# A change to a kernel

A Trainium2 kernel in raw Bass. Each change is traced through the code before it is run; then its result is given, and at the end why.

## The inputs

From the reference program:

~~~python
D_MODEL = 1024
BATCH = 1
SEQ = 512
DEPTH = 2
DEC_BATCH = 1
DEC_SEQ = 64
PAST_LEN = 256
CHUNK = 64
Q_BLOCK = 128
N_EVEN = (DEPTH + 1) // 2
N_ODD = DEPTH // 2
DEEP_ALPHA = (2.0 * DEPTH) ** 0.25
DEEP_BETA = (8.0 * DEPTH) ** -0.25
EPS = 1e-6
D_FF = 2816
GDN_H = 4
GDN_DK = 128
GDN_DV = 128
GDN_CONV = 4
GDN_QKV = GDN_H * (2 * GDN_DK + GDN_DV)
MLA_H = 4
MLA_NOPE = 128
MLA_ROPE = 64
MLA_V = 128
MLA_Q_LORA = 256
MLA_KV_LORA = 128
MLA_SCALE = (MLA_NOPE + MLA_ROPE) ** -0.5
ROPE_THETA = 10000.0
OFF_Z = GDN_QKV
OFF_B = OFF_Z + GDN_H * GDN_DV
OFF_A = OFF_B + GDN_H
OFF_QA = OFF_A + GDN_H
OFF_KVA = OFF_QA + MLA_Q_LORA
IN_COLS = OFF_KVA + MLA_KV_LORA + MLA_ROPE
MIX_OUT = GDN_H * GDN_DV + MLA_H * MLA_V
S5_M = 16
S5_G = D_MODEL // S5_M
S5_P = 64
kernel_name = 'hybrid_streaming_gdn_mla_s5'
~~~

The reference program's inputs, by name, type and shape:

~~~text
x_prompt: float32 [1, 512, 1024]
x_sample: float32 [1, 64, 1024]
c_prompt: float32 [1, 1024]
c_sample: float32 [1, 1024]
cache_mla_latent: float32 [1, 1, 256, 128]
cache_mla_krope: float32 [1, 1, 256, 64]
state_gdn: float32 [1, 1, 4, 128, 128]
state_gdn_conv: float32 [1, 1, 3, 1536]
state_s5_re: float32 [1, 1, 64, 64]
state_s5_im: float32 [1, 1, 64, 64]
w_ada: float32 [2, 1024, 9216]
b_ada: float32 [2, 9216]
ln_g: float32 [2, 3, 1024]
ln_b: float32 [2, 3, 1024]
w_ff_in: float32 [2, 2, 1024, 5632]
w_ff_out: float32 [2, 2, 2816, 1024]
w_mix_in: float32 [1, 1024, 2504]
gdn_conv_w: float32 [1, 4, 1536]
gdn_a_log: float32 [1, 4]
gdn_dt_bias: float32 [1, 4]
gdn_norm_w: float32 [1, 128]
mla_q_norm: float32 [1, 256]
mla_w_q_b: float32 [1, 256, 768]
mla_kv_norm: float32 [1, 128]
mla_w_kv_b: float32 [1, 128, 1024]
w_mix_out: float32 [1, 1024, 1024]
s5_lambda_re: float32 [1, 64, 64]
s5_lambda_im: float32 [1, 64, 64]
s5_log_dt: float32 [1, 64]
s5_b_re: float32 [1, 64, 64, 16]
s5_b_im: float32 [1, 64, 64, 16]
s5_c_re: float32 [1, 64, 16, 64]
s5_c_im: float32 [1, 64, 16, 64]
s5_d: float32 [1, 1024]
s5_w_glu: float32 [1, 1024, 1024]
s5_w_out: float32 [1, 1024, 1024]
~~~

## The kernel

This version passes the check below. Parts that the changes do not touch are left out, as marked.

~~~python
from contextlib import ExitStack
import numpy as np
import concourse.bass as bass
from concourse import mybir
F32 = mybir.dt.float32
F32R = mybir.dt.float32r
ALU = mybir.AluOpType
ACT = mybir.ActivationFunctionType
AX = mybir.AxisListType
P = 128
D = 1024
KD = D // P
SEQ, DEC = 512, 64
TOKENS = SEQ + DEC
HALF = TOKENS // 2
# ... lines 16 to 18 left out
ALPHA = (2.0 * 2) ** 0.25
EPS = 1e-6
# ... lines 21 to 24 left out
SQ = 4
# ... lines 26 to 41 left out
MLA_SCALE = float((128 + 64) ** -0.5)
C_EPS = 0
# ... lines 44 to 49 left out
C_RNS = C_ALOG + 1
C_RNB = C_RNS + 1
C_OEPS = C_RNB + 1
C_HPI = C_OEPS + 1
C_LNS = C_HPI + 1
C_LNB = C_LNS + 1
NCOLS = C_LNB + 1
# ... lines 57 to 69 left out
class Chain:
    def __init__(self, eng, sem):
        self.eng, self.sem, self.n = eng, sem, 0
    def step(self, ins):
        self.n += 1
        ins.then_inc(self.sem, 1)
        self.eng.wait_ge(self.sem, self.n)
def trunk(nc, i, o):
    stack = ExitStack()
    sem = lambda name: stack.enter_context(nc.semaphore(name))
# ... lines 80 to 106 left out
    ident = re("ident", [P, P])
    mean_w = re("mean_w", [P, P])
# ... lines 109 to 116 left out
    cols = re("cols", [P, NCOLS])
# ... lines 118 to 120 left out
    c_act = rt("c_act", [P, 2, D])
    ada_w = rt("ada_w", [P, 2, 2, D])
    ada_out = rt("ada_out", [P, 2, D])
    uf = nc.alloc_sbuf_tensor_at("uf", [P, KD, TOKENS], F32, offset=A0)
    u_f32 = nc.alloc_sbuf_tensor_at("u_f32", [P, KD, TOKENS], F32, offset=U0 + KD * TOKENS * 4)
    def ln_scratch(n, at):
        hi = A0 + at * TOKENS * 4
        lo = hi + HS * TOKENS * 4
        return (nc.alloc_sbuf_tensor_at(f"sq{n}", [P, SQ, HALF], F32, offset=hi),
                nc.alloc_sbuf_tensor_at(f"ln_std{n}", [P, 2, HALF], F32, offset=lo),
                nc.alloc_sbuf_tensor_at(f"ln_rstd{n}", [P, 2, HALF], F32, offset=lo + TOKENS * 4))
    ln_tail = ln_scratch("_tail", SEGS[1][1])
    ln_front = (nc.alloc_sbuf_tensor_at("sq_front", [P, SQ, HALF], F32, offset=A0),
                nc.alloc_sbuf_tensor_at("ln_std_front", [P, 2, HALF], F32, offset=A0 + 2 * TOKENS * 4),
                nc.alloc_sbuf_tensor_at("ln_rstd_front", [P, 2, HALF], F32, offset=A0 + 3 * TOKENS * 4))
    def ln_tiles(n):
        return ln_front if n == 4 else ln_tail
# ... lines 138 to 142 left out
    ada_w1 = nc.alloc_sbuf_tensor_at("ada_w1", [P, KD, D], F32, offset=A0)
    ps = nc.alloc_psum_tensor("ps", [P, 8, 512], F32)
    def pair(n, width=HALF):
        return ps[:, 2 * n:2 * n + 2, 0:width]
    s_in = sem("conditioning_loaded")
    s_in2 = sem("conditioning_loaded_again")
    s_cst = sem("constants_loaded")
    s_w0 = [sem(f"first_modulation_weights_{n}") for n in range(4)]
    s_w1 = [sem(f"second_modulation_weights_{n}") for n in range(4)]
    s_ada_w = [sem(f"modulation_weights_{n}") for n in range(2)]
    s_ada_c = sem("conditioning_ready")
    s_late = sem("late_constants_loaded")
    s_ada_t = sem("modulation_tile_summed")
    s_mod0 = sem("first_modulation_row_summed")
    s_mod1 = sem("second_modulation_row_summed")
    s_raw = [sem(f"weight_block_loaded_{n}") for n in range(NS)]
    s_whi = sem("weight_hi_ready")
    s_wlo = sem("weight_lo_ready")
    s_blk = sem("block_product_done")
    s_bh = sem("first_half_product_done")
    s_ra = sem("first_half_residual_ready")
    s_evac = sem("block_banks_free")
    s_sg = sem("silu_ready")
    s_hh = sem("hidden_hi_ready")
    s_hl = sem("hidden_ready")
    s_ts = sem("ln_tile_sum_ready")
    s_mean = sem("ln_mean_ready")
    s_cen = sem("ln_centred")
# ... lines 171 to 176 stand in the diff
    s_sv = sem("u_scales_ready")
    s_uhi = sem("u_hi_ready")
    s_up = sem("u_ready")
    s_x = sem("x_ready")
    s_dve = sem("vector_step")
    s_act = sem("scalar_step")
    s_out = sem("outputs_stored")
    first = {}
    n = 0
    for name, count in STREAM:
        first[name] = n
        n += count
    n_blocks = n
    done = lambda name: first[name] + dict(STREAM)[name]
    WIDTH = []
    for name, count in STREAM:
        w_ = (SEGS[int(name[-1])][1] * P if name[:3] == "out" else KD * P if name in ("mix_out", "s5_out") else BLOCK)
        WIDTH += [1536, 1024] if name == "mla" else [w_] * count
    def stream_load(sp, name, src):
        for b in range(dict(STREAM)[name]):
            g = first[name] + b
            if g >= NS:
                sp.wait_ge(s_blk, g - NS + 1)
            sp.dma_start(w_raw[:, g % NS, 0:WIDTH[g]], src(b)).then_inc(s_raw[g % NS], 16)
    def split_hi(act, g):
# ... lines 202 to 205 left out
    def split_lo(dve, g):
        if g >= n_blocks:
            return
        dve.wait_ge(s_raw[g % NS], 16 * (g // NS + 1))
        dve.wait_ge(s_whi, g + 1)
        dve.tensor_tensor(w_lo[:, g % NS, 0:WIDTH[g]], w_raw[:, g % NS, 0:WIDTH[g]],
                          w_hi[:, g % NS, 0:WIDTH[g]].bitcast(F32), ALU.subtract).then_inc(s_wlo, 1)
# ... lines 213 to 223 left out
    def weights(g, tiles, kk):
        return [w[:, g % NS, 0:kk * tiles * P].rearrange("p (k m c) -> p k m c", k=kk, m=tiles) for w in (w_hi, w_lo)]
    def keep_warm(pe, bank_, count):
        w = w_hi[:, first["mla"] % NS, :]
# ... lines 228 to 231 left out
    def product(pe, name, b, tiles, kk, mov_hi, mov_lo, ready=None):
        g, hi, lo = first[name] + b, tile_of(mov_hi), tile_of(mov_lo)
        wh, wl = weights(g, tiles, kk)
        pe.wait_ge(s_wlo, g + 1)
        if g >= 2:
            pe.wait_ge(s_evac, g - 1)
        for m_ in range(tiles):
            for k in range(kk):
                if ready is not None and m_ == 0:
                    ready(k)
                mm = three(pe, pair(2 * (b % 2) + m_), wh[:, k, m_, :], wl[:, k, m_, :],
                           halves(hi(k)), halves(lo(k)), k == 0, k == kk - 1)
        mm.then_inc(s_blk, 1)
    def half_step(pe, g, b, tiles, kk, hi, lo, a, k):
        wh, wl = weights(g, tiles, kk)
        for m_ in range(tiles):
            mm = three_half(pe, pair(2 * (b % 2) + m_)[:, a, :], wh[:, k, m_, :], wl[:, k, m_, :],
                            halves(hi(k))[:, a, :], halves(lo(k))[:, a, :], k == 0, k == kk - 1)
        return mm
    def head(pe, name, n):
        g, hi, lo = first[name], tile_of(u_hi), tile_of(u_lo)
        pe.wait_ge(s_wlo, g + 1)
        if n:
            pe.wait_ge(s_ra, 2 * n)
        for k in range(KD):
            wait_u_half(pe, n, 0, k)
            half_step(pe, g, 0, 2, KD, hi, lo, 0, k)
            if n and k == 1:
                late_mean(pe, n - 1, 1)
        if n:
# ... lines 262 to 267 stand in the diff
                if b == 0:
                    wait_u_half(pe, n, 1, k)
                mm = half_step(pe, g + b, b, 2, KD, hi, lo, 1, k)
            mm.then_inc(s_blk, 1)
    def tail(pe, name, n, kk, mov_hi, mov_lo):
        g, hi, lo = first[name] + KD - 2, tile_of(mov_hi), tile_of(mov_lo)
        for b in range(2):
            pe.wait_ge(s_wlo, g + b + 1)
            pe.wait_ge(s_evac, g + b - 1)
            if b:
                mean_of_sum(pe, n, 1)
            for k in range(kk):
                mm = half_step(pe, g + b, b, 1, kk, hi, lo, 0, k)
# ... lines 281 to 293 stand in the diff
        for b in range(KD - 2):
            product(pe, name, b, 1, kk, mov_hi, mov_lo, ready if b == 0 else None)
        tail(pe, name, n, kk, mov_hi, mov_lo)
    def ffn_sync(sp, f):
        for s, (j0, n) in enumerate(SEGS):
            win, wout = i["w_in"][f], i[f"w_out{s}"][f]
            stream_load(sp, f"in{f}{s}", lambda b: win[j0 + b, :, :])
            stream_load(sp, f"out{f}{s}", lambda b: wout[b, :, :])
    def ffn_tensor(pe, f):
        n_ln = (0, 2, 3, 5)[f]
        for s, (j0, n) in enumerate(SEGS):
            name = f"in{f}{s}"
            if s == 0:
                head(pe, name, n_ln)
            for b in range(0 if s else 2, n):
                product(pe, name, b, 2, KD, u_hi, u_lo)
            h0 = FT * f + j0
            hidden = lambda k: pe.wait_ge(s_hl, h0 + (n - 2 if k == 0 else n)) if k in (0, n - 2) else None
            if s == 0:
                for b in range(KD):
                    product(pe, f"out{f}{s}", b, 1, n, h_hi, h_lo, hidden if b == 0 else None)
            else:
                out_tensor(pe, f"out{f}{s}", n_ln, n, h_hi, h_lo, hidden)
    def ffn_scalar(act, f):
        for s, (j0, n) in enumerate(SEGS):
            g0 = first[f"in{f}{s}"]
            for b in range(n):
                split_hi(act, g0 + b + 2)
                act.wait_ge(s_blk, g0 + b + 1)
                act.activation(halves(sg[:, b % 2, :]), pair(2 * (b % 2)), ACT.Silu).then_inc(s_sg, 1)
            g1 = first[f"out{f}{s}"]
# ... lines 325 to 330 left out
    def ffn_vector(dve, f):
        site = (0, 2, 3, 5)[f]
        stages = s5_parameter_stages_vector(dve) if f == 2 else {}
        for s, (j0, n) in enumerate(SEGS):
            g0, h0 = first[f"in{f}{s}"], FT * f + j0
            for b in range(n):
                split_lo(dve, g0 + b + 2)
                dve.wait_ge(s_sg, h0 + b + 1)
                dve.tensor_tensor(halves(hf[:, b % 2, :]), pair(2 * (b % 2) + 1), halves(sg[:, b % 2, :]),
# ... lines 340 to 350 left out
            if s == 0:
                gate_vector(dve, site)
                for b in range(KD):
                    split_lo(dve, first[f"out{f}0"] + b + 2)
# ... lines 355 to 360 left out
    def residual_part(dve, site, b, lo, hi, st):
        a = lo // HALF
        return dve.scalar_tensor_tensor(out=x[:, b, lo:hi], in0=pair(2 * (b % 2))[:, a, lo - a * HALF:hi - a * HALF],
                                        scalar=res_gate[:, site, b, st:st + 1], in1=x[:, b, lo:hi], op0=ALU.mult,
                                        op1=ALU.add)
    def residual(dve, name, site, b):
        dve.wait_ge(s_blk, first[name] + b + 1)
        residual_part(dve, site, b, 0, HALF, 0)
        residual_second_half(dve, site, b)
    def residual_second_half(dve, site, b):
        residual_part(dve, site, b, HALF, SEQ, 0)
        residual_part(dve, site, b, SEQ, TOKENS, 1).then_inc(s_evac, 1)
    def out_vector(dve, name, n, stages={}):
        g1 = first[name]
        for b in range(KD - 2):
            split_lo(dve, g1 + b + 2)
            residual(dve, name, n, b)
            if b in stages:
                stages[b]()
        ln_vector(dve, name, n)
    def half(t, k, a):
        return t[:, k, a * HALF:a * HALF + HALF]
    SUM_STEPS = KD - 2
    def mean_of_sum(pe, n, a):
        pe.wait_ge(s_ts, SUM_STEPS * n + (SUM_STEPS if a == 0 else SUM_STEPS - 1))
        pe.matmul(pair(1)[:, a, :], mean_w[:, :], tile_sum(n)[:, a * HALF:a * HALF + HALF], start=True, stop=False)
    def mean_tile(pe, k, a):
        return pe.matmul(pair(1)[:, a, :], mean_w[:, :], half(x, k, a), start=False, stop=k == KD - 1)
    def late_mean(pe, n, a):
        if a == 0:
            pe.wait_ge(s_ra, 2 * n + 2)
        else:
            pe.wait_ge(s_evac, done(LN_NAMES[n]))
        for k in range(KD - 1 if a == 0 else KD - 2, KD):
            m = mean_tile(pe, k, a)
        m.then_inc(s_mean, 1)
    def square_sums(pe, n, a):
# ... lines 398 to 405 stand in the diff
        g_next = done(name)
        sq, ln_std, _ = ln_tiles(n)
        for a in range(2):
            split_hi(act, g_next + a)
            for k in range(KD):
                act.wait_ge(s_cen, ln_count(n, a, k))
                if a or k >= SQ:
# ... lines 413 to 419 stand in the diff
            for k in range(KD):
                act.wait_ge(s_nrm, ln_count(n, a, k))
                act.activation(half(x, k, a), half(x, k, a), ACT.Identity, scale=ln_g[:, n, k:k + 1],
                               bias=ln_b[:, n, k:k + 1]).then_inc(s_x, 1)
    def u_full(n):
        return uf if n == 4 else u_f32
    def u_scalar(act, n, a, between={}):
        act.wait_ge(s_sv, n + 1)
        if n == 4:
            act.wait_ge(s_blk, done("out21"))
        lo, hi = (0, HALF) if a == 0 else (HALF, SEQ)
        for k in range(KD):
            if k in between:
                between[k]()
            if n:
                act.wait_ge(s_nrm, ln_count(n - 1, a, k))
            act.activation(u_full(n)[:, k, lo:hi], x[:, k, lo:hi], ACT.Identity, scale=u_scale[:, n, k, 0:1],
                           bias=u_shift[:, n, k, 0:1]).then_inc(s_uf, 1)
            if n != 4:
                wait_modulated(act, n, a, k)
                act.activation(half(u_hi, k, a), half(u_f32, k, a), ACT.Copy).then_inc(s_uhi, 1)
    def u_sample(dve, n, k):
        if n:
            dve.wait_ge(s_nrm, ln_count(n - 1, 1, k))
        dve.tensor_scalar(span(u_full(n)[:, k, :], 1), span(x[:, k, :], 1), u_scale[:, n, k, 1:2],
                          u_shift[:, n, k, 1:2], ALU.mult, ALU.add).then_inc(s_us, 1)
# ... lines 446 to 450 left out
    def u_gpsimd(pool, n):
        for a in range(2):
            for k in range(KD):
                pool.wait_ge(s_uhi, ln_count(nth(n), a, k))
                pool.tensor_tensor(half(u_lo, k, a), half(u_f32, k, a), half(u_hi, k, a).bitcast(F32),
                                   ALU.subtract).then_inc(s_up, 1)
    def sum_gpsimd(pool, n):
        for b in range(1, KD - 2):
            pool.wait_ge(s_evac, first[LN_NAMES[n]] + b + 1)
            if b >= 2:
                pool.wait_ge(s_ts, SUM_STEPS * n + b - 1)
            pool.tensor_tensor(tile_sum(n)[:, :], x[:, 0, :] if b == 1 else tile_sum(n)[:, :], x[:, b, :],
                               ALU.add).then_inc(s_ts, 1)
        pool.wait_ge(s_ra, 2 * n + 1)
        pool.wait_ge(s_ts, SUM_STEPS * n + SUM_STEPS - 1)
        pool.tensor_tensor(tile_sum(n)[:, 0:HALF], tile_sum(n)[:, 0:HALF], half(x, KD - 2, 0),
                           ALU.add).then_inc(s_ts, 1)
    def wait_u_half(eng, n, a, k):
        eng.wait_ge(s_up, ln_count(nth(n), a, k))
    def wait_u(eng, n):
        wait_u_half(eng, n, 1, KD - 1)
    def ln_vector(dve, name, n):
        g_next = done(name)
        ln_std, ln_rstd = ln_tiles(n)[1:]
        if n < NMOD - 1:
# ... lines 476 to 500 stand in the diff
            return
        u_sample(dve, n + 1, KD - 1)
        wait_modulated(dve, n + 1)
        dve.wait_ge(s_nrm, ln_count(n, 1, KD - 1))
        for k in range(KD):
            dve.tensor_scalar(x[:, k, :], x[:, k, :], ln_g[:, n, k:k + 1], ln_b[:, n, k:k + 1],
                              ALU.mult, ALU.add).then_inc(s_x, 1)
        dve.wait_ge(s_x, KD * (n + 1))
    def ada_product(dve, w, t, st, n):
        flat = mod[:, :, :, :].rearrange("p c k b -> p (c k) b")
        ts = slice(t, t + 1) if isinstance(t, int) else bass.ds(t, 1)
        return dve.scalar_tensor_tensor(out=ada_out[:, n % 2, :], in0=w, scalar=1.0, in1=c_act[:, st, :],
                                        op0=ALU.mult, op1=ALU.mult,
                                        accum_out=flat[:, ts, st:st + 1].rearrange("p a b -> p (a b)"))
    def ada_sync(sp):
        sp.dma_start(c_col[:, :, :], i["c_col"]).then_inc(s_in, 16)
        sp.dma_start(c_act[:, :, :], i["c"]).then_inc(s_in, 16)
        for j in range(4):
            sp.dma_start(ada_w0[:, 2 * j:2 * j + 2, :, :],
                         i["w_ada0"][:, 2 * j:2 * j + 2, :, :]).then_inc(s_w0[j], 16)
            sp.dma_start(ada_w1[:, 2 * j:2 * j + 2, :], i["w_ada"][:, 2 * j:2 * j + 2, :]).then_inc(s_w1[j], 16)
    def conditioning_scalar(act, loaded, again):
        act.wait_ge(loaded, 16 if again else 32)
        if not again:
            act.activation(c_col[:, :, :], c_col[:, :, :], ACT.Silu)
# ... lines 526 to 556 left out
    def with_bias(dve, c, src):
        bias = b_ada[:, c, :].rearrange("p (k b) -> p k b", b=1).broadcast_to([P, KD, 2])
        return dve.tensor_tensor(mod[:, c, :, :], src, bias, ALU.add)
# ... lines 560 to 573 left out
    def gate_vector(dve, n):
        dve.wait_ge(s_ada_t, 2 * KD * (3 * n + 1))
        chains["dve"].step(with_bias(dve, 3 * n + 2, mod[:, 3 * n + 2, :, :]))
        w = 1.0 if n % 3 == 1 else 0.5
        chains["dve"].step(dve.tensor_scalar(res_gate[:, n, :, :], mod[:, 3 * n + 2, :, :], 1.0, w / ALPHA,
                                             ALU.add, ALU.mult))
    def scale_vector(dve, n):
        link = chains["dve"].step
        shift, scale = mod[:, 3 * n, :, :], mod[:, 3 * n + 1, :, :]
# ... lines 583 to 585 left out
        link(with_bias(dve, 3 * n + 1, scale))
        if n == 0:
            dve.tensor_scalar(u_scale[:, 0, :, :], scale, 1.0, None, ALU.add)
# ... lines 589 to 591 left out
        g = ln_g[:, n - 1, :].rearrange("p (k b) -> p k b", b=1).broadcast_to([P, KD, 2])
        b = ln_b[:, n - 1, :].rearrange("p (k b) -> p k b", b=1).broadcast_to([P, KD, 2])
        link(dve.tensor_scalar(scale, scale, 1.0, None, ALU.add))
        dve.tensor_tensor(u_scale[:, n, :, :], scale, g, ALU.mult)
        link(dve.tensor_tensor(u_shift[:, n, :, :], scale, b, ALU.mult))
# ... lines 597 to 635 left out
    M_SLOT = (first["mla"] + 1) % NS
    assert WIDTH[first["mla"] + 1] * 4 + 2 * BYTES <= BLOCK * 4
# ... lines 638 to 640 left out
    ru3.at = U0 + HEADS * TOKENS * 4
    sqo = ru3("sqo", [P, HEADS, TOKENS])
    ru3.at = U0 + 14 * TOKENS * 4
# ... lines 644 to 655 left out
    rt3.at = PP0
# ... lines 657 to 700 left out
    g_in = first["mix_in"]
    g_mla = first["mla"]
# ... lines 703 to 706 left out
    def mix_gpsimd(pool):
# ... lines 708 to 713 left out
        pool.wait_ge(s_blk, g_mla)
# ... lines 715 to 722 left out
    def late_pair(ti):
        return pair(ti % 2)
    def wait_late_tile(eng, ti):
        if ti % 2 == 0:
            eng.wait_ge(s_ld, ti // 2 + 1)
        else:
            eng.wait_ge(s_blk, g_in + LATE + ti // 2 + 1)
    def mix_in_tensor(pe):
# ... lines 731 to 734 left out
        for ti in range(LATE_TILES):
# ... lines 736 to 746 left out
            mm.then_inc(s_blk if m_ else s_ld, 1)
# ... lines 748 to 758 left out
    def mix_in_scalar(act):
        def evacuate(src, t):
            act.activation(xp[:, t:t + 1, 3:3 + HALF], src[:, 0:1, :], ACT.Copy)
            act.activation(xp[:, t:t + 1, 3 + HALF:3 + SEQ], src[:, 1:2, 0:SEQ - HALF], ACT.Copy)
            return act.activation(xp[:, t:t + 1, SEQ + 6:PADW], src[:, 1:2, SEQ - HALF:HALF], ACT.Copy)
# ... lines 764 to 768 left out
        for b in range(LATE):
            split_hi(act, g_in + b + 2)
            act.wait_ge(s_blk, g_in + b + 1)
            if b == 0:
                wait_u(act, 1)
            for m_ in range(2):
                last = evacuate(pair(2 * (b % 2) + m_), 2 * b + m_)
# ... lines 776 to 810 left out
    def mix_in_vector(dve):
# ... lines 812 to 816 left out
        def conv(t):
            if t >= 2:
                dve.wait_ge(s_qkv, t - 1)
            for a in range(CONV):
                wcol = cols[:, C_CONV + 4 * t + a:C_CONV + 4 * t + a + 1]
                if a:
                    dve.wait_ge(s_conv, 4 * t + a)
                    ins = dve.scalar_tensor_tensor(out=ctmp[:, t % 2, 0:W], in0=xp[:, t, a:a + W],
# ... lines 825 to 829 left out
        for b in range(LATE):
            split_lo(dve, g_in + b + 2)
# ... lines 832 to 834 left out
        for b in range(LATE, 6):
            split_lo(dve, g_in + b + 2)
# ... lines 837 to 840 left out
        split_lo(dve, g_in + 8)
        norm_start(dve)
        norm_inverse(dve, 0)
        split_lo(dve, g_in + 9)
        for j in range(4):
            norm_apply(dve, j)
        split_lo(dve, g_in + 10)
# ... lines 848 to 852 left out
        split_lo(dve, g_in + 11)
# ... lines 854 to 872 left out
    def norm_sum(pe, n_):
        pe.wait_ge(s_nsq, n_ + 1)
        j = n_ if n_ < 8 else (0, 0, 1)[n_ - 8]
        for a in range(2):
            m = pe.matmul(pair(2)[0:16, a, :], onecol[:, 15 - j:31 - j], halves(norm_buffer(n_))[:, a, :],
                          start=n_ in (0, 8), stop=n_ in (7, 10))
        m.then_inc(s_nss, 1)
    def norm_std(act, part):
        if part == 0:
            act.wait_ge(s_nss, 8)
            act.activation(halves(rn[0:8, :]), pair(2)[0:8], ACT.Sqrt, bias=cols[0:8, C_RNB:C_RNB + 1],
                           scale=cols[0:8, C_RNS:C_RNS + 1]).then_inc(s_nst, 1)
        else:
            act.wait_ge(s_nss, 11)
            act.activation(halves(rn[32:34, :]), pair(2)[0:2], ACT.Sqrt, bias=cols[0:2, C_LNB:C_LNB + 1],
                           scale=cols[0:2, C_LNS:C_LNS + 1]).then_inc(s_nst, 1)
    def norm_inverse(dve, part):
        dve.wait_ge(s_nst, part + 1)
        r = rn[0:8, :] if part == 0 else rn[32:34, :]
        dve.reciprocal(r, r).then_inc(s_rn, 1)
    SPREAD_PAIR = (2, 3, 2, 3, 2, 3, 3, 2, 3, 2)
    SPREAD_FREE = (0, 0, 1, 2, 3, 4, 6, 5, 7, 8)
    def norm_spread(pe, j):
# ... lines 896 to 901 left out
        for a in range(2):
            m = pe.matmul(pair(SPREAD_PAIR[j])[:, a, :], ident[r, c:c + 1].broadcast_to([r.stop - r.start, P]),
                          halves(rn[r, :])[:, a, :], start=True, stop=True)
        m.then_inc(s_rb, 1)
    def norm_apply(dve, j):
        dve.wait_ge(s_rb, j + 1)
        spread = pair(SPREAD_PAIR[j])
        if j < 8:
            ins = dve.tensor_tensor(halves(qkv[:, j, :]), halves(qkv[:, j, :]), spread, ALU.mult)
        elif j == 8:
            for m_ in range(2):
                ins = dve.scalar_tensor_tensor(out=halves(qa[:, m_, :]), in0=halves(qa[:, m_, :]),
                                               scalar=cols[:, C_QN + m_:C_QN + m_ + 1], in1=spread,
                                               op0=ALU.mult, op1=ALU.mult)
        else:
            ins = dve.scalar_tensor_tensor(out=halves(ckv[:, 0:TOKENS]), in0=halves(kvraw[:, :]),
                                           scalar=cols[:, C_KVN:C_KVN + 1], in1=spread,
                                           op0=ALU.mult, op1=ALU.mult)
        ins.then_inc(s_ru, 1)
    def gates_first(act):
        step = lambda ins, n_: (ins.then_inc(s_ga, 1), act.wait_ge(s_ga, n_))
        act.wait_ge(s_gv, 1)
        step(act.activation(rows[0:4, :], misc[64:68, :], ACT.Sigmoid), 1)
        step(act.activation(t1[0:4, :], misc[96:100, :], ACT.Identity, bias=cols[96:100, C_DT:C_DT + 1]), 2)
        step(act.activation(t2[0:4, :], t1[0:4, :], ACT.Abs), 3)
    def gates_softplus(act):
        step = lambda ins, n_: (ins.then_inc(s_ga, 1), act.wait_ge(s_ga, n_))
        step(act.activation(t2[0:4, :], t2[0:4, :], ACT.Exp, scale=-1.0), 4)
        step(act.activation(t2[0:4, :], t2[0:4, :], ACT.Ln, bias=1.0), 5)
        step(act.activation(cols[0:4, C_ALOG:C_ALOG + 1], cols[0:4, C_ALOG:C_ALOG + 1], ACT.Exp), 6)
    def gates_second(act):
        step = lambda ins, n_: (ins.then_inc(s_ga, 1), act.wait_ge(s_ga, n_))
        act.wait_ge(s_gv, 5)
        step(act.activation(rows[32:36, :], gcum[0:4, :], ACT.Copy), 7)
        step(act.activation(t3[0:4, :], gcum[0:4, :], ACT.Exp), 8)
        step(act.activation(rows[96:100, :], t1[0:4, :], ACT.Exp), 9)
# ... lines 938 to 944 left out
    def gates_decay(dve):
# ... lines 946 to 949 left out
        chains["dve"].step(dve.tensor_scalar(t1[0:4, :], t1[0:4, :], cols[0:4, C_ALOG:C_ALOG + 1], -1.0, ALU.mult,
# ... lines 951 to 954 left out
        dve.tensor_tensor(t1[0:4, :].rearrange("p (c t) -> p c t", t=CH),
                          g3[:, :, CH - 1:CH].broadcast_to([4, 9, CH]), g3, ALU.subtract).then_inc(s_gv, 1)
# ... lines 957 to 965 left out
    def norms_tensor(pe):
# ... lines 967 to 969 left out
        for b, t0, n_ in BLK:
            m = pe.transpose(ps[0:n_, b // 4, (b % 4) * P:(b % 4) * P + P], rows[:, t0:t0 + n_], ident[:, :])
        m.then_inc(s_ct, 1)
    def bank(n_, rows_=P, width=P):
# ... lines 974 to 983 left out
    def gdn_tensor(pe):
        def gram(b, t0, n_):
# ... lines 986 to 993 left out
            for h in range(HEADS):
                m = pe.matmul(bank(0, P, n_)[:, h, :], ident[0:4, h:h + 1].broadcast_to([4, P]),
# ... lines 996 to 1007 left out
            for i_, f in ((3, k), (4, v)):
                for h in range(HEADS):
                    m = pe.transpose(bank(i_, n_)[:, h, :], f(h), ident[:, :])
                m.then_inc(s_g1[w], 1)
            keep_warm(pe, 7, 6)
        def first_product(b, n_, lv):
# ... lines 1014 to 1020 left out
            for h in range(HEADS):
                m = pe.matmul(bank(level_banks(w)[0], n_, n_)[:, h, :], cm[0:n_, h, 0:n_],
                              zi[0:n_, h, 0:n_] if lv else ident[0:n_, 0:n_], start=True, stop=True)
# ... lines 1024 to 1076 left out
    def gdn_scalar(act):
        def keyed(b, n_):
# ... lines 1079 to 1084 left out
            for h in range(HEADS):
                act.activation(kp[0:n_, h, :], bank(3, n_)[:, h, :], ACT.Copy, scale=col(2, h))
            for h in range(HEADS):
                act.activation(kd[0:n_, 4 * b + h, :], bank(3, n_)[:, h, :], ACT.Copy, scale=col(3, h))
            act.wait_ge(s_g1[w], 5 * j + 5)
            for h in range(HEADS):
                ins = act.activation(vp[0:n_, h, :], bank(4, n_)[:, h, :], ACT.Copy, scale=col(0, h))
            ins.then_inc(s_kv[w], 1)
        act.wait_ge(s_col, 1)
        for j_, blocks in enumerate(PAIRS_OF_BLOCKS):
            for b, t0, n_ in blocks:
# ... lines 1096 to 1098 left out
                act.activation(dl[0:n_, :, 0:n_], dl[0:n_, :, 0:n_], ACT.Exp, scale=-1.0).then_inc(s_de[w], 1)
# ... lines 1100 to 1121 left out
    def gdn_vector(dve):
        link = chains["dve"].step
        mask = lambda m_, n_: masks[0:n_, m_:m_ + 1, 0:n_].broadcast_to([n_, HEADS, n_])
        def scaled(b, t0, n_):
# ... lines 1126 to 1141 left out
            for h in range(HEADS):
                ins = dve.scalar_tensor_tensor(out=dl[0:n_, h, 0:n_], in0=bank(1, n_, n_)[:, h, :], scalar=col(0, h),
# ... lines 1144 to 1159 left out
        def start(b, n_):
# ... lines 1161 to 1163 left out
            one = ident[0:n_, 0:n_].rearrange("p (a c) -> p a c", a=1).broadcast_to([n_, HEADS, n_])
# ... lines 1165 to 1185 left out
        dve.wait_ge(s_blk, g_mla)
# ... lines 1187 to 1245 left out
    def chunk_next_state(dve, c):
# ... lines 1247 to 1250 left out
        for h in range(HEADS):
            ins = dve.scalar_tensor_tensor(out=st[:, s, h, :], in0=st[:, s, h, :], scalar=ge[:, h, c:c + 1],
# ... lines 1253 to 1292 left out
    def onorm_std(act):
        act.wait_ge(s_nss, 15)
        act.activation(halves(ostd[0:4, :]), pair(2)[0:4], ACT.Sqrt, bias=cols[0:4, C_OEPS:C_OEPS + 1],
                       scale=1.0 / P).then_inc(s_nst, 1)
# ... lines 1297 to 1302 left out
    def onorm_sums(pe):
        pe.wait_ge(s_oc, 9)
        for h in range(HEADS):
            pe.wait_ge(s_nsq, 11 + h + 1)
            for a in range(2):
                m = pe.matmul(pair(2)[0:16, a, :], onecol[:, 15 - h:31 - h], halves(sqo[:, h, :])[:, a, :],
                              start=h == 0, stop=h == 3)
            m.then_inc(s_nss, 1)
    def onorm_spread(pe):
        pe.wait_ge(s_rn, 3)
        for h in range(HEADS):
# ... lines 1314 to 1317 left out
            for a in range(2):
                m = pe.matmul(pair(GATED_PAIR[h])[:, a, :], ident[0:4, h:h + 1].broadcast_to([4, P]),
                              halves(oinv[0:4, :])[:, a, :], start=True, stop=True)
            m.then_inc(s_rb, 1)
    def onorm_vector(dve):
        dve.wait_ge(s_zs, 1)
        for h in range(HEADS):
            dve.wait_ge(s_nsq, 11 + h + 1)
            dve.scalar_tensor_tensor(out=og[:, h, :], in0=og[:, h, :], scalar=cols[:, C_NORMW:C_NORMW + 1],
                                     in1=zg[:, h, :], op0=ALU.mult, op1=ALU.mult).then_inc(s_zs, 1)
        dve.wait_ge(s_nst, 3)
        dve.reciprocal(oinv[0:4, :], ostd[0:4, :]).then_inc(s_rn, 1)
# ... lines 1330 to 1333 left out
        for h in range(HEADS):
            dve.wait_ge(s_rb, 10 + h + 1)
            dve.wait_ge(s_zs, h + 2)
            dve.tensor_tensor(halves(og[:, h, :]), halves(og[:, h, :]), pair(GATED_PAIR[h]), ALU.mult).then_inc(s_ru, 1)
# ... lines 1338 to 1369 left out
    def mla_tensor(pe):
# ... lines 1371 to 1373 left out
        for m_ in range(6):
# ... lines 1375 to 1379 left out
            for k in range(2):
                mm = three(pe, pair(QUERY_PAIR[m_]), wq[0][:, k, m_, :], wq[1][:, k, m_, :],
                           halves(cq_hi[:, k, :]), halves(cq_lo[:, k, :]), k == 0, k == 1)
            mm.then_inc(s_mp if m_ < 5 else s_blk, 1)
# ... lines 1384 to 1388 left out
        for h in range(HEADS):
            pe.wait_ge(s_ru, 10 + h + 1)
            mm = three(pe, pair(GATED_PAIR[h], KPAD // 2), wkv[0][:, h * P:h * P + P], wkv[1][:, h * P:h * P + P],
                       kh[0], kh[1], True, True)
            mm.then_inc(s_mp, 1)
        for t in range(7):
# ... lines 1395 to 1398 left out
            mm.then_inc(s_mp if t < 6 else s_blk, 1)
        pe.wait_ge(s_evac, g_mla + 2)
        pe.wait_ge(s_late, 32)
        for n_, (w, src) in enumerate(((swap[:, 0, :], qr[:, 0, :]), (swap[:, 0, :], qr[:, 1, :]),
                                       (swap[0:64, 1, :], misc[0:64, :]), (swap[0:64, 2, :], misc[0:64, :]))):
            for a in range(2):
                mm = pe.matmul(pair(n_)[:, a, :], w, halves(src)[:, a, :], start=True, stop=True)
# ... lines 1406 to 1409 left out
        for n in range(NU + 3):
# ... lines 1411 to 1421 left out
            if 2 <= n < NU + 2:
# ... lines 1423 to 1427 left out
                for t in range(-(-nk // P)):
                    w = min(P, nk - t * P)
                    mm = pe.transpose(ps[0:w, 2 + u % 2, t * P:t * P + nq], pp[0:nq, u % 3, t * P:t * P + w],
                                      ident[0:nq, 0:nq])
# ... lines 1432 to 1443 left out
    def mla_scalar(act):
        for m_ in range(6):
            act.wait_ge(s_mp if m_ < 5 else s_blk, m_ + 1 if m_ < 5 else g_mla + 1)
            dst = qn[:, m_, :] if m_ < 4 else qr[:, m_ - 4, :]
            act.activation(halves(dst), pair(QUERY_PAIR[m_]), ACT.Copy).then_inc(s_me if m_ < 5 else s_evac, 1)
# ... lines 1449 to 1452 left out
        for h in range(HEADS):
            act.wait_ge(s_mp, 6 + h)
            act.activation(kn[:, h, :].rearrange("p (a t) -> p a t", a=2), pair(GATED_PAIR[h], KPAD // 2),
                           ACT.Copy).then_inc(s_me, 1)
        act.wait_ge(s_ol, 4)
        for t in range(7):
            act.wait_ge(s_mp if t < 6 else s_blk, 10 + t if t < 6 else g_mla + 2)
            act.activation(vt[:, t, :], ps[:, VALUE_BANK[t], :], ACT.Copy).then_inc(s_me if t < 6 else s_evac, 1)
        split_hi(act, g_mla + 3)
        for n in range(NU + 3):
            if n < NU:
# ... lines 1464 to 1467 left out
                act.activation(pp[0:nq, n % 3, 0:nk], score(n, nq, 0, nk), ACT.Exp, bias=sm[0:nq, 1, n:n + 1],
                               scale=MLA_SCALE, accum_out=sm[0:nq, 2, n:n + 1]).then_inc(s_sx, 1)
# ... lines 1470 to 1488 left out
    def mla_vector(dve):
        link = chains["dve"].step
        split_lo(dve, g_mla + 2)
        split_lo(dve, g_mla + 3)
        dve.wait_ge(s_rope, 32)
        for j in range(2):
            dve.wait_ge(s_rp, j + 1)
            link(dve.tensor_tensor(halves(rtmp[:, :]), pair(j), halves(rope[:, 1, :]), ALU.mult))
# ... lines 1497 to 1500 left out
        link(dve.tensor_tensor(halves(kr[:, 0:TOKENS]), pair(2), halves(rope[:, 0, :]), ALU.mult))
        link(dve.tensor_tensor(halves(rtmp[:, :]), pair(3), halves(rope[:, 1, :]), ALU.mult))
        dve.tensor_tensor(kr[:, 0:TOKENS], kr[:, 0:TOKENS], rtmp[:, :], ALU.add).then_inc(s_kr, 1)
        for n in range(NU + 3):
# ... lines 1505 to 1512 left out
            if 1 <= n <= NU:
# ... lines 1514 to 1516 left out
                link(dve.reciprocal(sm[0:nq, 3, u:u + 1], sm[0:nq, 2, u:u + 1]))
# ... lines 1518 to 1533 left out
    def out_scalar(act, name, n):
        for b in range(KD - 2):
            split_hi(act, first[name] + b + 2)
# ... lines 1537 to 1561 left out
    S_SLOT = (first["glu"] + 2) % NS
# ... lines 1563 to 1637 left out
    def s5_sync(sp):
        glu = lambda b: i["w_glu"][b, :, :]
        g0 = first["glu"]
        for b in range(4):
# ... lines 1642 to 1646 left out
            sp.wait_ge(s_blk, g - NS + 1)
# ... lines 1648 to 1663 left out
    C2 = float(2 * np.pi - C1)
    BIG = 12582912.0
    CLIP = 3.1415925
    def turns(eng, link, a, r):
        link(eng.tensor_scalar(r, a, float(1 / (2 * np.pi)), BIG, ALU.mult, ALU.add))
# ... lines 1669 to 1675 left out
    def power_row(a, w):
        return steps[:, a:a + w].rearrange("p (q j) -> p q j", q=1).broadcast_to([P, PAIRS, w])
# ... lines 1678 to 1703 left out
    def s5_parameter_stages_vector(dve):
        link = chains["s5"].step
# ... lines 1706 to 1711 left out
        def one_frame():
# ... lines 1713 to 1720 left out
            link(tt(p3(ang, W), one(th).broadcast_to([P, PAIRS, W]), power_row(0, W), ALU.mult))
            link(tt(pw[:, 0, :, :], one(lrdt).broadcast_to([P, PAIRS, W]), power_row(0, W), ALU.mult))
# ... lines 1723 to 1731 left out
        def input_matrix():
# ... lines 1733 to 1736 left out
            link(dve.reciprocal(den, den))
# ... lines 1738 to 1746 left out
            crb, cib = (one(v).broadcast_to([P, PAIRS, 16]) for v in (cr, ci))
# ... lines 1748 to 1754 left out
        def last_states():
# ... lines 1756 to 1764 left out
            link(dve.tensor_reduce(sc[:, 3, 0:16], ident[:, :].rearrange("p (g m) -> p m g", g=8), AX.X, ALU.add))
            tt(d_diag[:, :, :], sc[:, 3, 0:16].rearrange("p (k m) -> p k m", k=1).broadcast_to([P, KD, 16]),
               d_skip[:, :].rearrange("p (k m) -> p k m", m=1).broadcast_to([P, KD, 16]), ALU.mult)
        def outer(n, w, m, first_op, second_op, d, ready):
            q = slice(4 * n, 4 * n + 4)
            pr, pi = (pw[:, z, q, 0:w].rearrange("p q (j b) -> p q j b", b=1).broadcast_to([P, 4, w, 16])
                      for z in range(2))
            mr, mi = (m[:, z, q, :].rearrange("p q (b c) -> p q b c", b=1).broadcast_to([P, 4, w, 16])
# ... lines 1773 to 1790 left out
        def turning_angles():
            dve.memset(bp[:, :, :, :], 0.0).then_inc(s_pv5, 1)
            link(tt(rot[:, 1, :, :], one(theta).broadcast_to([P, PAIRS, NC]), power_row(17, NC), ALU.mult))
# ... lines 1794 to 1798 left out
        def decay():
            link(dve.tensor_copy(rho[:, :, :], one(radius).broadcast_to([P, PAIRS, NC])))
# ... lines 1801 to 1809 left out
    def s5_parameter_stages_scalar(act):
        step = lambda ins, n_: (ins.then_inc(s_pa, 1), act.wait_ge(s_pa, n_))
        def time_step():
            act.wait_ge(s_ada_t, 4 * ADA_UNITS)
            act.wait_ge(s_par, 16 * 5)
            step(act.activation(sc[:, 0, :], par[:, 2, :], ACT.Exp), 1)
        def powers():
# ... lines 1817 to 1820 left out
            step(act.activation(pw[:, 1, :, :], a3, ACT.Sin), 2)
            step(act.activation(r3, a3, ACT.Abs), 3)
            step(act.activation(r3, r3, ACT.Sin, scale=-1.0, bias=cols[:, C_HPI:C_HPI + 1]), 4)
# ... lines 1824 to 1829 left out
        def frame():
            act.wait_ge(s_pv5, 3)
            step(act.activation(rot[:, 0, :, :], rot[:, 1, :, :], ACT.Abs), 5)
            act.activation(rot[:, 1, :, :], rot[:, 1, :, :], ACT.Sin)
            step(act.activation(rot[:, 0, :, :], rot[:, 0, :, :], ACT.Sin, scale=-1.0,
                                bias=cols[:, C_HPI:C_HPI + 1]), 6)
        return {"out20": {1: time_step, 2: powers}, "out21": {1: input_pairs, 5: frame}}
    def s5_vector(dve):
        link = chains["s5"].step
# ... lines 1839 to 1880 left out
        g0 = first["glu"]
        for b in range(4):
# ... lines 1883 to 1892 left out
            split_lo(dve, g0 + b + 2)
# ... lines 1894 to 1930 left out
    def s5_scalar(act):
# ... lines 1932 to 1968 left out
        g0 = first["glu"]
        for b in range(4):
            act.wait_ge(s_blk, g0 + b + 1)
            for m_ in range(2):
                if b >= 1:
                    act.wait_ge(s_gl, 2 * b + m_ - 1)
                ins = act.activation(halves(sg[:, m_, :]), pair(2 * (b % 2) + m_), ACT.Sigmoid)
# ... lines 1976 to 1979 left out
    def s5_tensor(pe):
        def end_matrix_turn(n):
# ... lines 1982 to 1984 left out
            for z in range(2):
                for q in range(4):
                    m = pe.transpose(ps[:, 2 + z, q * P:q * P + P], be[:, n % 2, z, q, :], ident[:, :])
            m.then_inc(s_et, 1)
        def lags(n):
            pe.wait_ge(s_wl[n % 3], 16 * (n // 3 + 1))
            for q in range(4):
# ... lines 1992 to 1994 left out
                pe.matmul(out[:, 0:16], ident[:, 32 * q:32 * q + 32], d_diag[:, n, :], start=False, stop=False)
                m = pe.matmul(out, bp[:, 1, 4 * n + q, :], powers_of[1], start=False, stop=True)
            m.then_inc(s_h5, 1)
        def frames_turn(n):
# ... lines 1999 to 2001 left out
            for j in range(SUB):
                m = pe.transpose(ps[0:NC, j // 4, (j % 4) * P:(j % 4) * P + P],
                                 uf[:, n, :].rearrange("p (c s) -> p s c", s=SUB)[:, SUB - 1 - j, :], ident[:, :])
            m.then_inc(s_t3, 1)
        def regroup(n):
            pe.wait_ge(s_u3, n + 1)
            for g in range(8):
                m = pe.transpose(ps[:, g // 4, (g % 4) * NC:(g % 4) * NC + NC], u3[0:NC, n % 2, g, :],
                                 ident[0:NC, 0:NC])
# ... lines 2011 to 2041 left out
        def output_turn(u):
# ... lines 2043 to 2045 left out
            for s in range(SUB):
                m = pe.transpose(ps[:, 6 + s // 4, (s % 4) * NC:(s % 4) * NC + NC], y3[0:NC, u % 2, s, :],
                                 ident[0:NC, 0:NC])
            m.then_inc(s_y5, 1)
        pe.wait_ge(s_evac, first["glu"])
# ... lines 2051 to 2075 left out
    constant_loads = [(ident[:, :], i["ident"]), (mean_w[:, :], i["mean_w"]), (onecol[:, :], i["onecol"]),
                      (b_ada[:, :, :], i["b_ada"]), (ln_g[:, :, :], i["ln_g"]), (ln_b[:, :, :], i["ln_b"]),
                      (cols[:, :], i["cols"])]
    chains = {}
# ... lines 2080 to 2090 left out
    def _(pool):
# ... lines 2092 to 2114 left out
        for a in range(2):
            for k in range(KD):
                pool.wait_ge(s_x, KD * (NMOD - 1) + KD * a + k + 1)
                pool.dma_start(half(o["y"], k, a), half(x, k, a)).then_inc(s_out, 16)
        pool.wait_ge(s_out, 16 * (2 * KD + STORES))
    @block.scalar
    def _(act):
        chains["act"] = Chain(act, s_act)
# ... lines 2123 to 2133 left out
        ffn_scalar(act, 2)
        s5_scalar(act)
        ffn_scalar(act, 3)
    @block.vector
    def _(dve):
        chains["dve"] = Chain(dve, s_dve)
        chains["s5"] = Chain(dve, s_s5v)
        ada_vector_first(dve)
        scale_vector(dve, 0)
        for b in range(2):
            split_lo(dve, b)
        for k in range(KD):
            u_sample(dve, 0, k)
        ffn_vector(dve, 0)
        mix_vector(dve)
        dve.wait_ge(s_ada_c, 2)
        ffn_vector(dve, 1)
        ffn_vector(dve, 2)
        s5_vector(dve)
        ffn_vector(dve, 3)
    @block.tensor
    def _(pe):
        ada_tensor_first(pe)
        ffn_tensor(pe, 0)
        mix_tensor(pe)
        ffn_tensor(pe, 1)
# ... lines 2160 to 2169 stand in the diff
    z = lambda c: np.zeros((D, c), np.float32)
    w = np.concatenate([w[:, 0:1536], w[:, 2312:2440], w[:, 2440:2504], w[:, 2048:2052], z(28), w[:, 2052:2056], z(28),
                        w[:, 2056:2312], w[:, 1536:2048]], axis=1)
    a["w_mix_in"] = tiles(w, 2, KD)
    qb = n["mla_w_q_b"][0].reshape(256, HEADS, 192)
    qb = np.concatenate([qb[:, :, 0:128].reshape(256, 512), qb[:, :, 128:].reshape(256, 256)], axis=1)
    a["w_q_b"] = tiles(qb, 6, 2)[0]
    kb = n["mla_w_kv_b"][0].reshape(128, HEADS, 256)
    a["w_kv_b"] = np.ascontiguousarray(np.concatenate([kb[:, :, 0:128].reshape(128, 512),
                                                       kb[:, :, 128:].reshape(128, 512)], axis=1))
    a["w_mix_out"] = tiles(n["w_mix_out"][0], 1, KD)
    a["conv_state"] = np.ascontiguousarray(n["state_gdn_conv"][0, 0].reshape(3, QT, P).transpose(2, 1, 0))
    a["gdn_state"] = np.ascontiguousarray(n["state_gdn"][0, 0].transpose(1, 0, 2))
    a["cache_latent"] = np.ascontiguousarray(n["cache_mla_latent"][0, 0].T)
    kt = n["cache_mla_krope"][0, 0].T
    a["cache_rope"] = np.concatenate([kt, kt])
    for k, src, per in (("w_glu", "s5_w_glu", 2), ("w_s5_out", "s5_w_out", 1)):
        a[k] = tiles(n[src][0], per, KD)
    two = lambda v: v.reshape(PAIRS, P, *v.shape[2:]).swapaxes(0, 1)
    a["s5_par"] = np.stack([two(v) for v in (n["s5_lambda_re"][0], n["s5_lambda_im"][0],
                                             np.repeat(n["s5_log_dt"][0][:, None], 64, axis=1),
                                             n["state_s5_re"][0, 0], n["state_s5_im"][0, 0])], axis=1)
    a["s5_b"] = np.stack([two(n["s5_b_re"][0]), two(n["s5_b_im"][0])], axis=1)
    a["s5_c"] = np.stack([two(n[k][0].swapaxes(1, 2)) for k in ("s5_c_re", "s5_c_im")], axis=1)
    a["s5_d"] = np.ascontiguousarray(n["s5_d"][0].reshape(KD, P).T)
    cols = np.zeros((P, NCOLS), np.float32)
    cols[:, C_EPS] = EPS / ALPHA ** 2
    cols[:, C_CONV:C_CONV + 48] = n["gdn_conv_w"][0].reshape(CONV, QT, P).transpose(2, 1, 0).reshape(P, 48)
    cols[:, C_NORMW] = n["gdn_norm_w"][0]
    cols[:, C_QN:C_QN + 2] = n["mla_q_norm"][0].reshape(2, P).T
    cols[:, C_KVN] = n["mla_kv_norm"][0]
    cols[96:100, C_DT] = n["gdn_dt_bias"][0]
    cols[0:4, C_ALOG] = n["gdn_a_log"][0]
    cols[0:8, C_RNS] = [128.0] * 4 + [1.0] * 4
    cols[0:8, C_RNB] = [128.0 * EPS] * 4 + [EPS] * 4
    cols[0:2, C_LNS] = [1.0 / 256, 1.0 / 128]
    cols[0:2, C_LNB] = EPS
    cols[:, C_OEPS] = EPS
    cols[:, C_HPI] = np.pi / 2
    a["cols"] = cols
def returned(r):
    y = r["y"].transpose(1, 0, 2).reshape(D, TOKENS).T
    conv = {s: r["conv_" + s].transpose(2, 1, 0).reshape(1, 1, 3, QT * P) for s in "ps"}
    gdn = {s: r["gdn_" + s].transpose(1, 0, 2)[None, None] for s in "ps"}
    lat, kr = r["latent"].T, r["krope"].T
    s5 = {s: [r["s5_" + s][:, z, :].T.reshape(1, 1, 64, 64) for z in range(2)] for s in "ps"}
    return (y[None, :SEQ], y[None, SEQ:], lat[None, None, :SEQ], kr[None, None, :SEQ], gdn["p"], conv["p"],
            *s5["p"], lat[None, None, SEQ:], kr[None, None, SEQ:], gdn["s"], conv["s"], *s5["s"])
def shape_constants():
    from numpy import arange, eye, float32, zeros
    t, s = arange(P)[:, None], arange(P)[None, :]
    masks = zeros((P, 7, P), float32)
    for lv in range(6):
        b = 1 << lv
        masks[:, lv, :] = (t // (2 * b) == s // (2 * b)) & (t // b % 2 == 1) & (s // b % 2 == 0)
    masks[:, 6, :] = (t // CH == s // CH) & (t <= s)
# ... lines 2226 to 2231 left out
    half = 32
    inv = (np.float32(10000.0) ** (-arange(half, dtype=float32) / float32(half))).astype(float32)
# ... lines 2234 to 2243 left out
    return {"steps": steps, "ident": eye(P, dtype=float32), "mean_w": np.full((P, P), 1.0 / D, float32), "masks": masks,
            "swap": swap, "onecol": onecol, "rope": rope, "blockdiag": bd.reshape(P, P)}
def kernel(**inputs):
# ... lines 2247 to 2252 left out
    def tiles(w, per, kk):
        nb = w.shape[1] // (per * P)
        w = w.reshape(kk, P, nb, per, P).transpose(2, 1, 0, 3, 4)
        return np.ascontiguousarray(w.reshape(nb, P, kk * per * P))
# ... lines 2257 to 2260 left out
    a["w_ada0"] = np.ascontiguousarray(n["w_ada"][0, :, 0:D].reshape(KD, P, KD, P).transpose(1, 2, 0, 3))
    wa = n["w_ada"].transpose(0, 2, 1).reshape(18 * KD, P, D)[KD:]
# ... lines 2263 to 2280 left out
~~~

## The check

Each version is built for the chip and then run in the instruction-level simulator with its race detector on. The run must end, and the outputs must be finite and agree with the reference within bounds. A version can fail by a data race, a semaphore race, a deadlock, NaN or inf, wrong values, a read of memory that it has not written, or a refusal by the build. The simulator fills memory that was never written with NaN and refuses most reads of bytes that still belong to an earlier tile.

## Change 1, to the kernel above

~~~diff
--- before.py
+++ after.py
@@ -171,6 +171,8 @@
     s_sq = sem("ln_square_ready")
     s_var = sem("ln_square_summed")
     s_std = sem("ln_std_ready")
+    s_ri = sem("ln_reciprocal_ready")
+    s_rs = sem("ln_reciprocal_spread")
     s_nrm = sem("ln_normed")
     s_uf = sem("u_prompt_modulated")
     s_us = sem("u_sample_modulated")
@@ -262,6 +264,8 @@
             square_sums(pe, n - 1, 1)
         pe.wait_ge(s_wlo, g + 2)
         for k in range(KD):
+            if n and k == 3:
+                rstd_spread(pe, n - 1, 1)
             half_step(pe, g + 1, 1, 2, KD, hi, lo, 0, k)
         for b in range(2):
             for k in range(KD):
@@ -281,13 +285,15 @@
             mm.then_inc(s_bh, 1)
         mean_of_sum(pe, n, 0)
         for k in range(kk):
-            if k == 4:
+            if k == 2:
                 late_mean(pe, n, 0)
             if k == 5:
                 square_sums(pe, n, 0)
             mm = half_step(pe, g, 0, 1, kk, hi, lo, 1, k)
         mm.then_inc(s_blk, 1)
         for k in range(kk):
+            if k == 10 - kk:
+                rstd_spread(pe, n, 0)
             mm = half_step(pe, g + 1, 1, 1, kk, hi, lo, 1, k)
         mm.then_inc(s_blk, 1)
     def out_tensor(pe, name, n, kk, mov_hi, mov_lo, ready=None):
@@ -398,8 +404,22 @@
         sq = ln_tiles(n)[0]
         for k in range(KD):
             pe.wait_ge(s_sq, ln_count(n, a, k))
-            pe.matmul(pair(3)[:, a, :], mean_w[:, :], sq[:, k % SQ, :], start=k == 0,
-                      stop=k == KD - 1).then_inc(s_var, 1)
+            for j in range(QUADS):
+                m = pe.matmul(quad_sums(a)[32 * j:32 * j + 32, :], mean_w[:, 32 * j:32 * j + 32],
+                              sq[:, k % SQ, QW * j:QW * j + QW], start=k == 0, stop=k == KD - 1)
+            m.then_inc(s_var, 1)
+    QUADS, QW = 4, HALF // 4
+    def quad_sums(a):
+        return pair(3)[:, a, 0:QW]
+    def spread_rstd(a):
+        return pair(3, 512)[:, a, P:P + HALF]
+    def rstd_spread(pe, n, a):
+        rstd = ln_tiles(n)[2]
+        pe.wait_ge(s_ri, 2 * n + a + 1)
+        for j in range(QUADS):
+            m = pe.matmul(spread_rstd(a)[:, QW * j:QW * j + QW], ident[:, 32 * j:32 * j + 1].broadcast_to([P, P]),
+                          rstd[:, a, 0:QW], start=True, stop=True)
+        m.then_inc(s_rs, 1)
     LN_NAMES = ("out01", "mix_out", "out11", "out21", "s5_out", "out31")
     ln_count = lambda n, a, k: 2 * KD * n + KD * a + k + 1
     def ln_scalar(act, name, n):
@@ -413,7 +433,8 @@
                     act.wait_ge(s_var, ln_count(n, a, k) - SQ)
                 act.activation(sq[:, k % SQ, :], half(x, k, a), ACT.Square).then_inc(s_sq, 1)
             act.wait_ge(s_var, ln_count(n, a, KD - 1))
-            act.activation(ln_std[:, a, :], pair(3)[:, a, :], ACT.Sqrt, bias=cols[:, C_EPS:C_EPS + 1]).then_inc(s_std, 1)
+            act.activation(ln_std[:, a, 0:QW], quad_sums(a), ACT.Sqrt,
+                           bias=cols[:, C_EPS:C_EPS + 1]).then_inc(s_std, 1)
             if n < NMOD - 1:
                 u_scalar(act, n + 1, a, s5_first_turn_scalar(act) if n == 3 and a else {})
                 continue
@@ -476,25 +497,24 @@
             scale_vector(dve, n + 1)
         dve.wait_ge(s_bh, 2 * n + 1)
         residual_part(dve, n, KD - 2, 0, HALF, 0).then_inc(s_ra, 1)
-        split_lo(dve, g_next)
         dve.wait_ge(s_bh, 2 * n + 2)
         residual_part(dve, n, KD - 1, 0, HALF, 0).then_inc(s_ra, 1)
         for a in range(2):
-            if a:
-                for b in range(KD - 2, KD):
-                    dve.wait_ge(s_blk, first[name] + b + 1)
-                    residual_second_half(dve, n, b)
             dve.wait_ge(s_mean, 2 * n + a + 1)
             for k in range(KD):
                 dve.tensor_tensor(half(x, k, a), half(x, k, a), pair(1)[:, a, :], ALU.subtract).then_inc(s_cen, 1)
-            if a:
-                split_lo(dve, g_next + 1)
+            split_lo(dve, g_next + a)
             dve.wait_ge(s_std, 2 * n + a + 1)
-            chains["dve"].step(dve.reciprocal(ln_rstd[:, a, :], ln_std[:, a, :]))
+            dve.reciprocal(ln_rstd[:, a, 0:QW], ln_std[:, a, 0:QW]).then_inc(s_ri, 1)
             dve.wait_ge(s_sq, ln_count(n, a, KD - 1))
             dve.wait_ge(s_cen, ln_count(n, a, KD - 1))
+            dve.wait_ge(s_rs, 2 * n + a + 1)
             for k in range(KD):
-                dve.tensor_tensor(half(x, k, a), half(x, k, a), ln_rstd[:, a, :], ALU.mult).then_inc(s_nrm, 1)
+                if a == 0 and k == KD - 2:
+                    for b in range(KD - 2, KD):
+                        dve.wait_ge(s_blk, first[name] + b + 1)
+                        residual_second_half(dve, n, b)
+                dve.tensor_tensor(half(x, k, a), half(x, k, a), spread_rstd(a), ALU.mult).then_inc(s_nrm, 1)
                 if a and n < NMOD - 1 and k:
                     u_sample(dve, n + 1, k - 1)
         if n == NMOD - 1:
@@ -2160,10 +2180,12 @@
         ffn_tensor(pe, 2)
         late_mean(pe, 3, 1)
         square_sums(pe, 3, 1)
+        rstd_spread(pe, 3, 1)
         s5_tensor(pe)
         ffn_tensor(pe, 3)
         late_mean(pe, 5, 1)
         square_sums(pe, 5, 1)
+        rstd_spread(pe, 5, 1)
     stack.close()
 def mixer_layout(a, n, tiles):
     w = n["w_mix_in"][0]
~~~

### Trace

1. The hunks, in order.
 - New semaphores s_ri and s_rs.
 - `head`: rstd_spread(n-1, 1) at k == 3 of block g+1.
 - `tail`: late_mean moves from k == 4 to k == 2; rstd_spread(n, 0) comes at k == 10-kk of the last block.
 - `square_sums`: four matmuls into quadrants of bank 6+a, columns 0:72. New helpers are quad_sums, spread_rstd and rstd_spread.
 - ACT Sqrt narrows to 72 columns.
 - `ln_vector`: split_lo moves, the reciprocal narrows and signals s_ri, s_rs is waited, and the second-half residuals move into the a=0 multiply loop. The multiply now reads PSUM.
 - End of the tensor program: two added rstd_spread calls.

2. Shapes: TOKENS = 576, HALF = 288, QW = 72, and 4*72 = 288. Spread columns are 128..415 of a 512-word bank, so both the 72-column sums and the spread fit one bank. For j = 3, the output is partitions 96..127, the stationary is mean_w[:, 96:128] (M=32), and the moving operand is sq columns 216..287. The output start 96 is a legal column tile.

3. Do four start=True groups in one bank spoil each other? The Trainium skill's PSUM page says the clear covers bank × written quadrants, and groups in different quadrants are independent. Each j owns one quadrant, and k = 0..7 accumulates there. Closed. In the spread, each j writes all partitions with start and stop in one matmul on disjoint columns. Clearing bits leaves data, and nothing accumulates afterwards.

4. Values: quadrant j holds the mean square of tokens 72j..72j+71 in all 32 rows, since mean_w sums all 128 input rows. Sqrt and reciprocal keep that layout. The spread multiplies ident column 32j by rstd, so every row m gets rstd[32j, n] at column 72j+n. That is the old rstd. A NaN in an unused row would poison the product through 0*NaN, but all 128 rows × 72 columns of rstd are written by the reciprocal. The read of ln_rstd by TensorE waits `s_ri >= 2n+a+1`, which matches one increment per (n, a).

5. Square buffer release: `m.then_inc(s_var, 1)` sits after j = 3. Matmuls complete in program order, so one increment per k covers all four reads of sq[k % 4]. ACT waits count minus 4 as before.

6. Tail cycle check, n = 0, first half. PE finishes s_bh 1 and 2; DVE makes s_ra 1 and 2; PE's late_mean at k=2 waits s_ra 2, which is reachable. DVE centres 8 tiles, ACT squares them, and PE at k=5 sums. DVE meanwhile does split_lo(g_next), needing s_raw and s_whi of g_next. ACT's split_hi(g_next) comes before its squares, so that load must already be reachable without the tail's blocks. Then s_std 1, s_ri 1, and PE's spread in the last block. Does `k == 10 - kk` ever miss? kk = 8 gives k = 2. For the FFN, kk is SEGS[1][1], whose definition is left out; 9 or 10 hit, 11 would not. The expression itself fits a longest kk of 10, and 22 FFN tiles (2816/128) split 12 and 10 would agree, but the printed lines do not prove it.

7. Moved residuals: at a=0, k=6, DVE waits s_blk for both last blocks. The last block needs only rstd_spread(n, 0), whose s_ri was raised earlier. No cycle. Next, late_mean(·, 1) in `head` at k=1 waits s_evac done(name); head's k=0,1 need only u tiles from nrm k=0,1, ahead of the residual, and the residual does not need head. Closed.

8. DVE's a=1 part: s_mean 2n+2 implies s_evac, which implies the residual writes of x second halves landed, so centring k=6,7 reads finished bytes. For a=0, s_mean implies s_ra 2n+2. Removing the chain step after the reciprocal leaves no DVE reader of rstd; its only reader is PE behind s_ri. The multiply still waits all s_sq and s_cen.

9. split_lo(g_next+1) stays after the a=1 centring. Head waits s_wlo g+2 after late_mean and square_sums of half 1, and DVE reaches the split before s_std. Then k=3 waits s_ri 2(n-1)+2. ACT computes Sqrt from s_var, already summed. Reachable.

10. Bank 6 life: ACT reads quad_sums(0), then s_std, s_ri, and PE writes the spread; so PE and ACT are ordered. DVE reads it for eight multiplies. The next PE write to bank 6 is head block g+1, m_=1, half 0, entered after wait_u_half(n, 0, 7), which descends from nrm a=0, k=7. Closed.

11. Bank 7 life: square_sums(·, 1) and spread 1 are followed in head by block 1 half 1. Block 0's loop first waits wait_u_half(n, 1, 7), behind nrm a=1, k=7. During DVE's bank 7 reads PE writes banks 4, 6, then 1 and 3. Bank 3 was last read by centring, ordered before. Closed.

12. Site 3 has no head: `rstd_spread(pe, 3, 1)` is followed by s5_tensor. DVE now reads bank 7 until nrm a=1, k=7, where formerly only ACT's Sqrt did. Does S5 write bank 7 sooner? frames_turn and regroup use banks 0 and 1, end_matrix_turn banks 2 and 3. output_turn uses 6 and 7, but needs later results. The bank of lags' `out` and some of the gating lines are left out. This point stays open. Site 5 has nothing after it on PE.

13. Legality: the multiply takes one PSUM and one SBUF input on VectorE; the reciprocal is SBUF only; the broadcast ident stationary matches the form used in norm_spread. WAR on rstd: DVE waits s_rs before going on, so PE's read ends before any next reciprocal.

14. Forecast: the printed orderings hold. The riskiest new access is DVE's read of spread_rstd in banks 6 and 7, closed at most sites by wait_u_half; the S5 entry and the unseen kk leave residual risk of a race or a hang. A pass is expected.

Verdict before the run: it passes the check (chance of passing: 80 in 100).

### Result

The version passed the check.

## Why change 1 passed

A near version failed with a data race:

~~~text
PsumBankConflict: PSUM bank conflict (core 0): PE WRITE(ps) and the earlier PE WRITE(ps) both use PSUM bank 6, partitions 0-31, and nothing orders them: the earlier instruction is PE instruction #3238 and engine PE is only synchronized with PE instructions through #3222. PSUM collision: two Tensor Engine matmuls from different row tiles (stationary operands at SBUF partitions 0 and 32, tiling mode 32x128) write the same PSUM bank quadrant (partitions 0-127 and 0-127) without ordering. The PE array runs different row tiles of one tiling mode concurrently; on trn2 this is NRT error 1004 (PSUM_COLLISION) at 4 or more fp32 columns per matmul and silently wrong sums at 1-2 columns.
[cut]
~~~

From that version to this one (the hunks that bear on the fault; 5 others are left out):

~~~diff
--- before.py
+++ after.py
@@ -418,6 +418,6 @@
         pe.wait_ge(s_ri, 2 * n + a + 1)
         for j in range(QUADS):
-            m = pe.matmul(spread_rstd(a)[:, QW * j:QW * j + QW], mean_w[32 * j:32 * j + 1, :],
-                          rstd[32 * j:32 * j + 1, a, 0:QW], start=True, stop=True)
+            m = pe.matmul(spread_rstd(a)[:, QW * j:QW * j + QW], ident[:, 32 * j:32 * j + 1].broadcast_to([P, P]),
+                          rstd[:, a, 0:QW], start=True, stop=True)
         m.then_inc(s_rs, 1)
     LN_NAMES = ("out01", "mix_out", "out11", "out21", "s5_out", "out31")
~~~

The riskiest place is `rstd_spread`. Four matmuls run back to back into one PSUM bank, each writing partitions 0-127, at columns 128 to 415 (four pieces of 72). No wait stands between them.

They are safe because every stationary operand is `ident[:, 32 * j:32 * j + 1].broadcast_to([P, P])` with `rstd[:, a, 0:QW]` moving. All 128 rows take part, so the four do not sit in different row tiles. The one-hot column picks row 32j, and the other finite rows add zero.

The near version took one row instead: `mean_w[32 * j:32 * j + 1, :]` with `rstd[32 * j:32 * j + 1, a, 0:QW]`. Its message names stationary operands at partitions 0 and 32, mode 32x128, both writing bank 6. That fits j = 0 and j = 1 with a = 0; the pair is likely, since the message prints no source line. Disjoint columns did not help. The rule is in the message and in the Trainium skill's PSUM page: different row tiles may not write one bank quadrant at once. At 72 columns both give error 1004 on the chip (not run).

`square_sums` also splits a bank four ways, but by output quadrant with all 128 rows stationary. Those are column tiles, which the same page allows.

Across engines, s_std, s_ri and s_rs order Sqrt, reciprocal, spread and multiply. `wait_u_half` holds the next printed `head` writes to banks 6 and 7.

The trace in hindsight. Steps 3, 4 and 10 carry most of the outcome, but the trace never asked whether the four spread matmuls lie in different row tiles. Step 3 settled has_written bits and step 13 settled only the operand form; step 4 stated the full 128-row contraction for its values, not as what avoids the collision.

Step 6 rested on the left-out value of SEGS[1][1]. The pass settles that `k == 10 - kk` is hit, since a miss would leave DVE waiting on s_rs. Step 12 left the S5 entry open because the bank of `out` in `lags` and some of the gates are left out; the simulator reported no race there, which says nothing of the chip.

To carry over. When several unsynchronised matmuls fill one PSUM bank quadrant, check the start partitions, row count and tiling mode of each stationary operand: slices at partitions 0 and 32 are different row tiles and, in one tiling mode, collide even on disjoint columns, while a one-hot operand over all 128 rows does not.
